# Layer-0 expert-output combine for one token tile moved from the Vector engine to the Scalar and GpSimd engines

A Trainium2 kernel in raw Bass, reviewed for correctness before it was run.

## The reference

~~~python
import math
import jax, jax.numpy as jnp
from jax import lax
import numpy as np
D_MODEL = 1024
BATCH = 1
SEQ = 512
DEPTH = 2
N_MIXERS = 2
RMS_EPS = 1e-6
NEG_INF = -1e30
A_HEADS = 16
A_KV_HEADS = 4
A_HEAD_DIM = D_MODEL // A_HEADS
A_WINDOW = 128
A_BLOCK = 128
A_IN = (A_HEADS + 2 * A_KV_HEADS) * A_HEAD_DIM
B_HEADS = 8
B_HEAD_DIM = D_MODEL // B_HEADS
B_CONV = 4
B_CHUNK = 64
B_IN = 4 * D_MODEL + 4 * B_HEADS
N_GROUPS = 4
EXPERTS_PER_GROUP = 8
N_EXPERTS = N_GROUPS * EXPERTS_PER_GROUP
TOP_K = 2
D_EXPERT = D_MODEL // 4
kernel_name = "hybrid_swa_gdn_hmoe_encoder"
def rmsnorm(x, g):
    xf = x.astype(jnp.float32)
    y = xf * lax.rsqrt(jnp.mean(xf * xf, axis=-1, keepdims=True) + RMS_EPS) * g.astype(jnp.float32)
    return y.astype(x.dtype)
def l2norm(x):
    return x * lax.rsqrt(jnp.sum(x * x, axis=-1, keepdims=True) + RMS_EPS)
def alibi_slopes(n_heads):
    return np.array([2.0 ** (-8.0 * (h + 1) / n_heads) for h in range(n_heads)], np.float32)
def windowed_attention(h, w_in, q_gain, k_gain, sink, w_out):
    B, S, _ = h.shape
    H, G, dh, BLK = A_HEADS, A_KV_HEADS, A_HEAD_DIM, A_BLOCK
    R = H // G
    nb = S // BLK
    proj = h @ w_in
    q, k, v = jnp.split(proj, [H * dh, (H + G) * dh], axis=-1)
    q = rmsnorm(q.reshape(B, S, H, dh), q_gain)
    k = rmsnorm(k.reshape(B, S, G, dh), k_gain)
    v = v.reshape(B, S, G, dh)
    qb = q.reshape(B, nb, BLK, G, R, dh)
    pad = ((0, 0), (BLK, BLK), (0, 0), (0, 0))
    kp = jnp.pad(k, pad).reshape(B, nb + 2, BLK, G, dh)
    vp = jnp.pad(v, pad).reshape(B, nb + 2, BLK, G, dh)
    kw = jnp.concatenate([kp[:, :-2], kp[:, 1:-1], kp[:, 2:]], axis=2)
    vw = jnp.concatenate([vp[:, :-2], vp[:, 1:-1], vp[:, 2:]], axis=2)
    scores = jnp.einsum('bnqgrd,bnkgd->bngrqk', qb, kw,
                        preferred_element_type=jnp.float32) * (dh ** -0.5)
    qi = np.arange(BLK)
    kj = np.arange(3 * BLK)
    dist = np.abs(BLK + qi[:, None] - kj[None, :]).astype(np.float32)
    s_abs = (np.arange(nb)[:, None] - 1) * BLK + kj[None, :]
    mask = (dist <= A_WINDOW)[None] & ((s_abs >= 0) & (s_abs < S))[:, None, :]
    slopes = alibi_slopes(H).reshape(G, R)
    alibi = -slopes[:, :, None, None] * dist[None, None]
    scores = jnp.where(mask[None, :, None, None], scores + alibi[None, None], NEG_INF)
    sink_b = sink.astype(jnp.float32).reshape(1, 1, G, R, 1, 1)
    m = jnp.maximum(jnp.max(scores, axis=-1, keepdims=True), sink_b)
    p = jnp.exp(scores - m)
    attn = p / (jnp.sum(p, axis=-1, keepdims=True) + jnp.exp(sink_b - m))
    out = jnp.einsum('bngrqk,bnkgd->bnqgrd', attn.astype(vw.dtype), vw)
    return out.reshape(B, S, H * dh) @ w_out
def short_conv(u, w):
    K, C = w.shape
    return lax.conv_general_dilated(u, w[:, None, :].astype(u.dtype), window_strides=(1,),
                                    padding=[(K // 2, K - 1 - K // 2)],
                                    dimension_numbers=('NWC', 'WIO', 'NWC'),
                                    feature_group_count=C)
def gated_delta_chunked(q, k, v, g, beta):
    B, H, S, dk = q.shape
    dv = v.shape[-1]
    C = B_CHUNK
    nc = S // C
    q = q * (dk ** -0.5)
    q, k, v = (t.reshape(B, H, nc, C, t.shape[-1]) for t in (q, k, v))
    g = g.reshape(B, H, nc, C)
    beta = beta.reshape(B, H, nc, C)
    gc = jnp.cumsum(g, axis=-1)
    tril = jnp.tril(jnp.ones((C, C), bool))
    strict = jnp.tril(jnp.ones((C, C), bool), -1)
    diff = gc[..., :, None] - gc[..., None, :]
    decay = jnp.where(tril, jnp.exp(jnp.where(tril, diff, 0.0)), 0.0)
    kb = k * beta[..., None]
    L = jnp.where(strict, jnp.einsum('bhnid,bhnjd->bhnij', kb, k) * decay, 0.0)
    a_mat = L + jnp.eye(C, dtype=L.dtype)
    rhs = jnp.concatenate([v * beta[..., None], kb * jnp.exp(gc)[..., None]], axis=-1)
    sol = lax.linalg.triangular_solve(a_mat, rhs, left_side=True, lower=True, unit_diagonal=True)
    u, w = sol[..., :dv], sol[..., dv:]
    intra = jnp.where(tril, jnp.einsum('bhnid,bhnjd->bhnij', q, k) * decay, 0.0)
    q_dec = q * jnp.exp(gc)[..., None]
    k_dec = k * jnp.exp(gc[..., -1:] - gc)[..., None]
    chunk_decay = jnp.exp(gc[..., -1])
    def step(state, xs):
        q_i, k_i, u_i, w_i, a_i, d_i = xs
        v_new = u_i - jnp.einsum('bhck,bhkv->bhcv', w_i, state)
        o_i = jnp.einsum('bhck,bhkv->bhcv', q_i, state) + jnp.einsum('bhcs,bhsv->bhcv', a_i, v_new)
        state = state * d_i[..., None, None] + jnp.einsum('bhck,bhcv->bhkv', k_i, v_new)
        return state, o_i
    xs = tuple(jnp.moveaxis(t, 2, 0) for t in (q_dec, k_dec, u, w, intra, chunk_decay))
    state0 = jnp.zeros((B, H, dk, dv), jnp.float32)
    _, o = lax.scan(step, state0, xs)
    return jnp.moveaxis(o, 0, 2).reshape(B, H, S, dv)
def gated_deltanet(h, w_in, conv_w, a_log, dt_bias, o_gain, w_out):
    B, S, D = h.shape
    H, dk = B_HEADS, B_HEAD_DIM
    proj = h @ w_in
    qkv, z, a, b = jnp.split(proj, [3 * D, 4 * D, 4 * D + 2 * H], axis=-1)
    qkv = jax.nn.silu(short_conv(qkv, conv_w))
    q, k, v = jnp.split(qkv, 3, axis=-1)
    def heads(t):
        return t.reshape(B, S, H, dk).transpose(0, 2, 1, 3).astype(jnp.float32)
    q, k, v = l2norm(heads(q)), l2norm(heads(k)), heads(v)
    a = a.astype(jnp.float32).reshape(B, S, 2, H).transpose(2, 0, 3, 1)
    b = b.astype(jnp.float32).reshape(B, S, 2, H).transpose(2, 0, 3, 1)
    A = jnp.exp(a_log.astype(jnp.float32))[:, None, :, None]
    g = -A * jax.nn.softplus(a + dt_bias.astype(jnp.float32)[:, None, :, None])
    beta = jax.nn.sigmoid(b)
    o_fwd = gated_delta_chunked(q, k, v, g[0], beta[0])
    def flip(t):
        return jnp.flip(t, axis=2)
    o_bwd = flip(gated_delta_chunked(flip(q), flip(k), flip(v), flip(g[1]), flip(beta[1])))
    o = (o_fwd + o_bwd).transpose(0, 2, 1, 3)
    o = rmsnorm(o, o_gain) * jax.nn.silu(z.reshape(B, S, H, dk).astype(jnp.float32))
    return o.reshape(B, S, D).astype(h.dtype) @ w_out
def hierarchical_moe(h, w_group, b_group, w_expert, b_expert, w_gate, w_up, w_down):
    B, S, D = h.shape
    t = h.reshape(B * S, D)
    g_logits = (t @ w_group).astype(jnp.float32) + b_group.astype(jnp.float32)
    g_prob, g_idx = lax.top_k(jax.nn.softmax(g_logits, axis=-1), 1)
    e_logits = ((t @ w_expert).astype(jnp.float32) + b_expert.astype(jnp.float32)
                ).reshape(-1, N_GROUPS, EXPERTS_PER_GROUP)
    e_sel = jnp.take_along_axis(e_logits, g_idx[:, :, None], axis=1)[:, 0]
    e_prob, e_idx = lax.top_k(jax.nn.softmax(e_sel, axis=-1), TOP_K)
    gate = g_prob * e_prob / jnp.sum(e_prob, axis=-1, keepdims=True)
    expert_id = g_idx * EXPERTS_PER_GROUP + e_idx
    combine = jnp.sum(jax.nn.one_hot(expert_id, N_EXPERTS, dtype=jnp.float32) * gate[..., None], axis=1)
    hid = jax.nn.silu(jnp.einsum('td,edf->tef', t, w_gate)) * jnp.einsum('td,edf->tef', t, w_up)
    hid = hid * combine[..., None].astype(hid.dtype)
    return jnp.einsum('tef,efd->td', hid, w_down).reshape(B, S, D)
def setup_inputs(seed: int = 0) -> dict:
    key = jax.random.key(seed)
    ks = jax.random.split(key, 24)
    n_a = (DEPTH + 1) // 2
    n_b = DEPTH // 2
    f32 = jnp.float32
    def nrm(k, shape, fan_in):
        return jax.random.normal(k, shape, f32) * fan_in ** -0.5
    def gain(k, shape):
        return 1.0 + 0.02 * jax.random.normal(k, shape, f32)
    dt = jnp.exp(jax.random.uniform(ks[12], (n_b, 2, B_HEADS), f32, math.log(1e-3), math.log(1e-1)))
    return {
        "x": jax.random.normal(ks[0], (BATCH, SEQ, D_MODEL), f32),
        "norm_mix": gain(ks[1], (DEPTH, D_MODEL)),
        "norm_ffn": gain(ks[2], (DEPTH, D_MODEL)),
        "attn_w_in": nrm(ks[3], (n_a, D_MODEL, A_IN), D_MODEL),
        "attn_q_gain": gain(ks[4], (n_a, A_HEAD_DIM)),
        "attn_k_gain": gain(ks[5], (n_a, A_HEAD_DIM)),
        "attn_sink": 0.5 * jax.random.normal(ks[6], (n_a, A_HEADS), f32),
        "attn_w_out": nrm(ks[7], (n_a, A_HEADS * A_HEAD_DIM, D_MODEL), A_HEADS * A_HEAD_DIM),
        "gdn_w_in": nrm(ks[8], (n_b, D_MODEL, B_IN), D_MODEL),
        "gdn_conv": nrm(ks[9], (n_b, B_CONV, 3 * D_MODEL), B_CONV),
        "gdn_a_log": jnp.log(jax.random.uniform(ks[10], (n_b, 2, B_HEADS), f32, 1.0, 16.0)),
        "gdn_dt_bias": dt + jnp.log(-jnp.expm1(-dt)),
        "gdn_o_gain": gain(ks[11], (n_b, B_HEAD_DIM)),
        "gdn_w_out": nrm(ks[13], (n_b, D_MODEL, D_MODEL), D_MODEL),
        "moe_w_group": nrm(ks[14], (DEPTH, D_MODEL, N_GROUPS), D_MODEL),
        "moe_b_group": 0.01 * jax.random.normal(ks[15], (DEPTH, N_GROUPS), f32),
        "moe_w_expert": nrm(ks[16], (DEPTH, D_MODEL, N_EXPERTS), D_MODEL),
        "moe_b_expert": 0.01 * jax.random.normal(ks[17], (DEPTH, N_EXPERTS), f32),
        "moe_w_gate": nrm(ks[18], (DEPTH, N_EXPERTS, D_MODEL, D_EXPERT), D_MODEL),
        "moe_w_up": nrm(ks[19], (DEPTH, N_EXPERTS, D_MODEL, D_EXPERT), D_MODEL),
        "moe_w_down": nrm(ks[20], (DEPTH, N_EXPERTS, D_EXPERT, D_MODEL), D_EXPERT),
    }
def reference(x, norm_mix, norm_ffn, attn_w_in, attn_q_gain, attn_k_gain, attn_sink, attn_w_out,
              gdn_w_in, gdn_conv, gdn_a_log, gdn_dt_bias, gdn_o_gain, gdn_w_out,
              moe_w_group, moe_b_group, moe_w_expert, moe_b_expert, moe_w_gate, moe_w_up, moe_w_down):
    for i in range(DEPTH):
        h = rmsnorm(x, norm_mix[i])
        j = i // N_MIXERS
        if i % N_MIXERS == 0:
            x = x + windowed_attention(h, attn_w_in[j], attn_q_gain[j], attn_k_gain[j],
                                       attn_sink[j], attn_w_out[j])
        else:
            x = x + gated_deltanet(h, gdn_w_in[j], gdn_conv[j], gdn_a_log[j], gdn_dt_bias[j],
                                   gdn_o_gain[j], gdn_w_out[j])
        h = rmsnorm(x, norm_ffn[i])
        x = x + hierarchical_moe(h, moe_w_group[i], moe_b_group[i], moe_w_expert[i], moe_b_expert[i],
                                 moe_w_gate[i], moe_w_up[i], moe_w_down[i])
    return x
_drawn_inputs = setup_inputs
def setup_inputs(seed=0):
    import zlib
    import numpy as np
    out = dict(_drawn_inputs(seed))
    spreads = {}
    factors = {'attn_k_gain': 2.669, 'gdn_o_gain': 2.962, 'moe_b_group': 2.872, 'attn_sink': 3.303}
    for name, (base, spread) in spreads.items():
        noise = np.random.default_rng([zlib.crc32(name.encode()), seed]).standard_normal(out[name].shape)
        drawn = base * np.exp(spread * noise) if base else spread * noise
        out[name] = __import__('jax').numpy.asarray(drawn.astype(out[name].dtype))
    for name, factor in factors.items():
        out[name] = (out[name] * factor).astype(out[name].dtype)
    return out
~~~

## The kernel before

This version passed the check below.

Parts that the change does not touch are left out, as marked.

~~~python
import numpy as np
import concourse.bass as bass
from concourse import mybir
from concourse.alu_op_type import AluOpType as ALU
from contextlib import ExitStack
F32 = mybir.dt.float32
F32R = mybir.dt.float32r
I32 = mybir.dt.int32
ACT = mybir.ActivationFunctionType
AX = mybir.AxisListType.X
P = 128
D = 1024
SEQ = 512
TT = SEQ // P
KC = D // P
EPS = 1e-6
PANEL = 512
A_HEADS, A_KV, A_DH = 16, 4, 64
A_IN = (A_HEADS + 2 * A_KV) * A_DH
BAND = 3 * P
SCORES = 12
FAR = 1e32
B_HEADS, B_DK = 8, 128
B_IN = 4 * D + 4 * B_HEADS
GROUPS, PER_GROUP = 4, 8
EXPERTS = GROUPS * PER_GROUP
F = D // 4
FC = F // P
SLOTS = 64
HALF = D // 2
PASSES = -(-SEQ // SLOTS)
ROWS = PASSES * SLOTS
NOBODY = 60000
RING = 3
AHEAD = 4
EARLY = 2
SLOT = (2 * KC * F) + FC * D
REPEL = -1e30
def build(nc, ap, out):
    ctx = ExitStack()
    with ctx:
        def sb(name, shape, dt=F32):
            return ctx.enter_context(nc.sbuf_tensor(name, shape, dt))
        def sem(name):
            return ctx.enter_context(nc.semaphore(name))
        def dram(name, shape):
            return nc.dram_tensor(name, shape, F32, kind="Internal").ap()
# ... lines 48 to 51 left out
        SHARED = (("ht", [P, KC, SEQ]), ("gain", [P, 2, D]), ("ring", [P, RING, SLOT]), ("arena", [P, 18432]))
        with ExitStack() as scope:
            ht, gain, ring, arena = [scope.enter_context(nc.sbuf_tensor(n, shape, F32)) for n, shape in SHARED]
# ... lines 55 to 64 left out
        bank = [ctx.enter_context(nc.psum_tensor(f"bank{i}", [P, PANEL], F32)) for i in range(8)]
# ... lines 66 to 83 left out
        GU_SLOTS, DN_SLOTS = 7, 8
# ... lines 85 to 87 left out
        PANELS_A = 5
        PAIR = 2 * KC * PANEL
        flat_ring = [v[:, :, :].rearrange("p r n -> p (r n)") for v in (ring, ring_r)]
        Q_AT = 17408 - 4096
        gain2 = arena[:, 17408:18432]
        SPLIT = (0, 1, 3, 4)
# ... lines 94 to 114 left out
        GB = PANELS_A
        PANELS = list(range(GB + 10))
        LOW_BY = {n: "pool" if GB < n < GB + 7 else "dve" for n in PANELS}
# ... lines 118 to 132 left out
        def split_gained_high(act, n, quarters=range(4)):
            for q in quarters:
                if q == 0:
                    act.wait_ge(panel_full[n % 2], 16 * (n // 2 + 1))
                for c in (2 * q, 2 * q + 1):
                    last = act.activation(panel(n, True, True)[:, c, :], panel(n)[:, c, :], ACT.Copy,
                                          scale=o_gain[:, c:c + 1])
                last.then_inc(panel_high, 1)
        def split_gained_low(dve, n, quarters=range(4)):
# ... lines 142 to 152 left out
        GU = 2 * KC * F
        ARENA_SLOT = 8960
        DN = FC * D
# ... lines 156 to 164 left out
        GU_LATE, DN_LATE = 3, 2
        GU_OF = [e % GU_SLOTS for e in range(EXPERTS - 4)] + [0, 3, 4, 5]
        DN_OF = [e % DN_SLOTS for e in range(EXPERTS - 1)] + [0]
# ... lines 168 to 176 left out
        CONSTS_IN, GDN_CONSTS_IN = 16 * 13, 16 * 25
# ... lines 178 to 182 left out
        TPN = [0, 2, 3, 5]
# ... lines 184 to 250 left out
        back = sem("back_sum")
        x_kept, x_again = sem("x_kept"), sem("x_again")
        def project_back_pe(pe, k, n, tpk):
            for half in range(2):
# ... lines 255 to 341 left out
        a = {n: sem("a_" + n) for n in (
            "proj", "proj_free", "squares", "sums", "roots", "unit", "qk_turned", "qk_copied",
            "scores", "biased", "bias", "negmax", "weights", "sink_less", "sink_w", "w_turned", "w_act", "w_dve",
            "values", "heads")}
        IN_ORDER = [2, 0, 1]
        UNITS_A, PAIRS_A = TT * A_HEADS, A_HEADS // 2
# ... lines 348 to 361 left out
        def attention_pe(pe):
# ... lines 363 to 384 left out
            for m in range(4, 8):
                turn_qk(pe, m)
            for k in range(UNITS_A // 2 + 6):
                pair = (2 * k, 2 * k + 1)
                if pair[0] < UNITS_A:
                    pe.wait_ge(a["qk_copied"], 5 + pair_of(pair[0]))
                    if k:
                        pe.wait_ge(a["biased"], 2 * k - 1)
                    else:
                        pe.wait_ge(a["proj_free"], 8)
                    for u in pair:
                        head, n = head_of(u), block_of(u)
                        bs, o = blocks(n), A_DH * (head % 2)
# ... lines 398 to 400 left out
                for u in (2 * k - 8, 2 * k - 7):
                    if 0 <= u < UNITS_A:
                        pe.wait_ge(a["weights"], u + 1)
                        if u >= 2:
# ... lines 405 to 409 left out
                for u in (2 * k - 10, 2 * k - 9):
                    if 0 <= u < UNITS_A:
                        hp, head, keys = pair_of(u), head_of(u), blocks(block_of(u))
                        pe.wait_ge(a["w_dve" if u % 2 else "w_act"], u // 2 + 1)
# ... lines 414 to 437 left out
        def attention_act(act):
# ... lines 439 to 455 left out
            for i in range(2):
                for t in range(TT):
                    evacuate(i, t)
            for G in range(UNITS_A // 4 + 2):
                for n in range(4):
                    u = 4 * G + n
# ... lines 462 to 465 left out
                    u -= 4
                    if 0 <= u < UNITS_A:
                        if n == 0:
                            act.wait_ge(a["negmax"], G)
                        s = s_ring[:, u % SCORES, 0:len(blocks(block_of(u))) * P]
                        act.activation(s, s, ACT.Exp, bias=top[:, 1, u:u + 1],
# ... lines 472 to 485 left out
        def attention_dve(dve, o):
# ... lines 487 to 526 left out
            dve.tensor_scalar(sink_neg, sink, -1.0, None, ALU.mult)
            for G in range(UNITS_A // 4 + 3):
                for n in range(4):
                    u = 4 * G + n
                    if u < UNITS_A:
                        head, w = head_of(u), len(blocks(block_of(u))) * P
                        at = P if block_of(u) == 0 else 0
# ... lines 534 to 538 left out
                        dve.tensor_tensor_reduce(out=s_ring[:, u % SCORES, 0:w], in0=bank[u % 3][:, 0:w],
                                                 in1=bias_of(head)[:, at:at + w], scale=1.0, scalar=-3e38,
                                                 op0=ALU.add, op1=ALU.max,
                                                 accum_out=top[:, 0, u:u + 1]).then_inc(a["biased"], 1)
                    if G >= 2 and u % 2 and u - 8 < UNITS_A:
                        copy_weights(dve, u - 8, "w_dve", dve.tensor_copy)
                    if n == 2 and G < 4:
# ... lines 546 to 552 left out
                if 3 <= G < 11:
                    split_low(dve, 3 + (G - 3) // 4, ((G - 3) % 4,))
                if 4 * G < UNITS_A:
                    hp, four = G // 2, slice(4 * G, 4 * G + 4)
                    dve.wait_ge(a["biased"], 4 * G + 4)
                    dve.scalar_tensor_tensor(
                        out=by_block(top[:, 1, four]), in0=by_block(top[:, 0, four]), scalar=-1.0,
                        in1=sink_neg[:, 2 * hp:2 * hp + 2].unsqueeze(1).to_broadcast([P, 2, 2]),
                        op0=ALU.mult, op1=ALU.min).then_inc(a["negmax"], 1)
                    if G % 2:
                        eight = slice(8 * hp, 8 * hp + 8)
                        dve.wait_ge(a["negmax"], G + 1)
                        dve.tensor_tensor(by_block(row_sum[:, 1, eight]), by_block(top[:, 1, eight]),
                                          sink[:, 2 * hp:2 * hp + 2].unsqueeze(1).to_broadcast([P, TT, 2]),
# ... lines 567 to 603 left out
        DIRS, LEVELS = 2, 7
        TOP, HB = LEVELS - 1, P // 2
        SIDES = (slice(0, HB), slice(HB, P))
        MASKS = 7
        MASKS_AT = 15360
# ... lines 609 to 674 left out
        y_out = ml.take(RING, HALF)
        y_in = [cut(2 * D * t, 2, D) for t in range(TT)]
        ml.at = 2 * D * TT
        logits = ml.take(TT, GROUPS + EXPERTS)
        oh_g = ml.take(TT, GROUPS)
        oh = ml.take(2, TT, EXPERTS)
        stat = ml.take(16, TT)
        g_exp = ml.take(TT, GROUPS)
        revs = ml.take(EXPERTS)
# ... lines 684 to 707 left out
        PER = dict(most=1, stored=16 * TT, routed=TT, logits=TT, pool_c=1, dve=2, exp_g=1, exp_e=1, onehots=1,
                   ranks=1, pos=1, placed=2 * TT, lists=1, idx=1, combined=TT)
        PER.update({n: EXPERTS for n in ("st", "turned", "xgt", "up", "silu", "hidden", "hid_turned", "hid_t",
                                         "y_sum", "y_copied")})
        s = {n: sem("moe_" + n) for n in PER}
        xg_full = [sem(f"xg_full{i}") for i in range(AHEAD)]
        y_stored = [sem(f"y_stored{i}") for i in range(RING)]
        y_back = x_in
        y_sent = x_in + gu_full[0:TT]
        Y_SENT = [16 + 32] * TT + [2 * 32 * GU_OF.count(i) for i in range(TT)]
        pick = dict(made=a["bias"], rows=a["sink_less"], kept=a["sink_w"])
        PICK = dict(made=A_HEADS, rows=PAIRS_A, kept=PAIRS_A)
# ... lines 720 to 813 left out
        LATE_DMA, LATE_WEIGHTS, LATE_STEPS, LATE = 16 * 4, 16 * 3, 11, EXPERTS * (PASSES - 1)
        STEP = dict(indices=2, turned=3, copied=4, gate_up=5, silu=6, hidden=7, hid_turned=8, hid_t=9, y=10,
# ... lines 816 to 938 left out
        def moe_act(act, l):
            act.wait_ge(s["dve"], 1 + l * PER["dve"])
            act.activation(g_exp, g_exp, ACT.Exp).then_inc(s["exp_g"], 1)
            act.wait_ge(s["dve"], 2 + l * PER["dve"])
            act.activation(stat[:, 6, :], stat[:, 5, :], ACT.Exp).then_inc(s["exp_e"], 1)
            act.wait_ge(s["idx"], 1 + l * PER["idx"])
            act.wait_ge(s["pool_c"], 1 + l * PER["pool_c"])
# ... lines 946 to 964 left out
        def moe_dve(dve, l, o):
# ... lines 966 to 968 left out
            def first_max(src, n, col, dst):
                o.step(dve.tensor_reduce(stat[:, col, :], src, AX, ALU.max))
                kk = key[:, :, 0:n]
                o.step(dve.tensor_tensor(kk, src, bc(stat[:, col, :], n), ALU.is_equal))
                o.step(dve.tensor_tensor(kk, kk, revs[:, 0:n].unsqueeze(1).to_broadcast([P, TT, n]), ALU.mult))
                o.step(dve.tensor_reduce(stat[:, 15, :], kk, AX, ALU.max))
                o.step(dve.tensor_tensor(dst, kk, bc(stat[:, 15, :], n), ALU.is_equal))
            dve.wait_ge(s["pool_c"], 1 + l * PER["pool_c"])
            dve.wait_ge(s["logits"], TT * (l + 1))
            first_max(lg, GROUPS, 0, oh_g)
            dve.tensor_tensor(g_exp, lg, bc(stat[:, 0, :], GROUPS), ALU.subtract).then_inc(s["dve"], 1)
            o.step(dve.tensor_scalar(oh_g, oh_g, -1.0, -REPEL, ALU.add, ALU.mult))
            e4 = "p t (g e) -> p t g e"
# ... lines 982 to 988 left out
            dve.tensor_tensor(oh_sum, oh[:, 0], oh[:, 1], ALU.add).then_inc(s["onehots"], 1)
            dve.tensor_tensor(stat[:, 5, :], stat[:, 2, :], stat[:, 1, :], ALU.subtract).then_inc(s["dve"], 1)
            for k in range(2):
                dve.tensor_tensor(entries[:, k].rearrange("p t (w e) -> p t w e", w=2),
# ... lines 993 to 1005 left out
                                      ).then_inc(s["placed"], 1)
            dve.wait_ge(s["placed"], (l + 1) * PER["placed"])
            for k in range(2):
                last = dve.tensor_tensor(picks[k].rearrange("p t (e n) -> p t e n", e=EARLY),
                                         at_slot[:, k, :, 0:SLOTS].unsqueeze(2).to_broadcast([P, TT, EARLY, SLOTS]),
                                         oh[:, k, :, 0:EARLY].unsqueeze(3).to_broadcast([P, TT, EARLY, SLOTS]),
                                         ALU.mult)
            o.step(last)
            dve.tensor_tensor(picks[0], picks[0], picks[1], ALU.add).then_inc(pick["made"], 1)
            o.step(dve.tensor_reduce(most_f, bank[1][:, TT * EXPERTS:(TT + 1) * EXPERTS], AX, ALU.max))
            dve.tensor_copy(most_i[:, :], most_f).then_inc(s["most"], 1)
            dve.wait_ge(s["lists"], 1 + l * PER["lists"])
            for w in range(2):
                last = dve.tensor_scalar(idx_i[:, w, :], bank[2][:, w * EXPERTS:(w + 1) * EXPERTS],
                                         first_of[:, w:w + 1], None, ALU.add)
            last.then_inc(s["idx"], 1)
            dve.wait_ge(pick["rows"], PICK["rows"] + 1 + l)
            dve.tensor_copy(xg[:, 0, HALF:D], pick_bank(1)[:, :]).then_inc(pick["kept"], 1)
            for k in range(2):
                last = dve.tensor_tensor(masked[:, k], oh[:, k], base.unsqueeze(1).to_broadcast([P, TT, EXPERTS]),
                                         ALU.mult)
            o.step(last)
            o.step(dve.tensor_reduce(pos_f.rearrange("p k t -> p (k t)"), masked.rearrange("p k t e -> p (k t) e"),
                                     AX, ALU.add))
            o.step(dve.tensor_tensor(pos_f, pos_f, rank_f, ALU.add))
            dve.tensor_copy(pos_i[:, :, :], pos_f).then_inc(s["pos"], 1)
            dve.wait_ge(s["exp_g"], 1 + l * PER["exp_g"])
            dve.wait_ge(s["exp_e"], 1 + l * PER["exp_e"])
            o.step(dve.tensor_reduce(stat[:, 7, :], g_exp, AX, ALU.add))
            o.step(dve.tensor_scalar(stat[:, 8, :], stat[:, 6, :], 1.0, None, ALU.add))
            o.step(dve.tensor_tensor(stat[:, 9, :], stat[:, 7, :], stat[:, 8, :], ALU.mult))
            o.step(dve.reciprocal(stat[:, 10, :], stat[:, 9, :]))
            o.step(dve.tensor_tensor(stat[:, 11, :], stat[:, 10, :], stat[:, 6, :], ALU.mult))
            def take_y(e):
                dve.wait_ge(s["y_sum"], e + 1 + l * PER["y_sum"])
                if e >= RING or l:
                    dve.wait_ge(y_stored[e % RING], 16 * (slot_uses(l, e % RING) + e // RING))
                dve.tensor_copy(y_out[:, e % RING, :], bank[3][:, :]).then_inc(s["y_copied"], 1)
            for e in range(EXPERTS):
                dve.wait_ge(s["silu"], e + 1 + l * PER["silu"])
                dve.tensor_tensor(hidden[:, e % RING, :], gated, bank[1][:, P:2 * P], ALU.mult
                                  ).then_inc(s["hidden"], 1)
                if e:
                    take_y(e - 1)
                dve.wait_ge(s["hid_turned"], e + 1 + l * PER["hid_turned"])
                dve.tensor_copy(hidden_t[:, e % RING, :], bank[2][:, 0:P]).then_inc(s["hid_t"], 1)
            take_y(EXPERTS - 1)
            def late(e, j, after):
                after(dma=2)
                dve.tensor_copy(idx_st[0:SLOTS, 0, :], late_f[0:SLOTS, :]).then_inc(late_step[l], 1)
                dve.tensor_scalar(idx_st[SLOTS:P, 0, :], late_f[SLOTS:P, :], 1.0, None, ALU.add
                                  ).then_inc(late_step[l], 1)
                after("silu")
                dve.tensor_tensor(hidden[:, 0, :], gated, bank[1][:, P:2 * P], ALU.mult).then_inc(late_step[l], 1)
                after("hid_turned")
                dve.tensor_copy(hidden_t[:, 0, :], bank[2][:, 0:P]).then_inc(late_step[l], 1)
                after("y")
                dve.tensor_copy(y_out[:, 0, :], bank[3][:, :]).then_inc(late_step[l], 1)
            late_passes(dve, l, None, late)
        def combine_best(dve, t, o):
            if t == 0:
                dve.wait_ge(x_again, 16 * TT)
            dve.wait_ge(y_back[t], 16 + 32)
            o.step(dve.scalar_tensor_tensor(out=x[:, t, :], in0=y_in[t][:, 0, :],
                                            scalar=stat[:, 10, t:t + 1], in1=x[:, t, :],
                                            op0=ALU.mult, op1=ALU.add))
        def combine_second(dve, t):
            dve.scalar_tensor_tensor(out=x[:, t, :], in0=y_in[t][:, 1, :],
                                     scalar=stat[:, 11, t:t + 1], in1=x[:, t, :],
                                     op0=ALU.mult, op1=ALU.add).then_inc(s["combined"], 1)
        def finish_dve(dve, o):
            dve.wait_ge(x_again, 16 * TT * 2)
            for k in range(2):
                for t in range(TT):
                    dve.wait_ge(y_sent[TT * k + t], Y_SENT[TT * k + t] + 16)
                    for c in (slice(0, D),) if (k, t) != (1, TT - 1) else (slice(0, HALF), slice(HALF, D)):
                        last = dve.scalar_tensor_tensor(out=x[:, t, c], in0=y_in[t][:, k, c],
                                                        scalar=stat[:, 10 + k, t:t + 1], in1=x[:, t, c],
                                                        op0=ALU.mult, op1=ALU.add)
                        if k:
                            last.then_inc(s["combined"], 1)
                        elif t == TT - 1:
                            o.step(last)
        def send_out(sp):
            for i in range(RING):
                sp.wait_ge(y_stored[i], 16 * slot_uses(2, i))
            for k in range(2):
                for t in range(TT):
                    r0 = k * SEQ + t * P
                    sp.dma_start(y_in[t][:, k, :], y_rows[1].rearrange("(r h) n -> r (h n)", h=2)[r0:r0 + P, :]
                                 ).then_inc(y_sent[TT * k + t], 16)
            for t in range(TT):
                halves = (slice(0, D),) if t < TT - 1 else (slice(0, HALF), slice(HALF, D))
                for i, c in enumerate(halves):
                    sp.wait_ge(s["combined"], TT + t + 1 + i)
                    sp.dma_start(out[0, t * P:(t + 1) * P, c], x[:, t, c]).then_inc(const_in, 16)
            sp.wait_ge(const_in, GDN_CONSTS_IN + 16 * (TT + 1))
        def read_back(sp, l):
            for i in range(RING):
                sp.wait_ge(y_stored[i], 16 * slot_uses(l + 1, i))
            for t in range(TT):
                for k in range(2):
                    r0 = k * SEQ + t * P
                    sp.dma_start(y_in[t][:, k, :], y_rows[l].rearrange("(r h) n -> r (h n)", h=2)[r0:r0 + P, :]
                                 ).then_inc(y_back[t], 16)
        def rows(w):
            return w.rearrange("(p c) n -> p c n", c=KC)
        HH, HALVES = 4, B_HEADS // 4
        CONV = 4
        CHANNELS = 3 * D // P
        gl = Layout()
        q_tr = gl.take(HH, SEQ)
        k_tr = gl.take(HH, SEQ)
        k_tok = gl.take(HH, TT, P)
        v_tok2 = gl.take(HH, TT, P)
        z_gate = cut(0, TT, D)
        ab_parts = arena_r[:, 12800:12800 + 2 * KC * 4 * B_HEADS].rearrange("p (w c n) -> p w c n", w=2, c=KC)
        state = gl.take(DIRS, HH * P)
        at0 = gl.at
        lm, lt_side = [[gl.take(HH, HB) for _ in range(2)] for _ in range(2)]
        w_buf, r_even = [[gl.take(HH, P) for _ in range(2)] for _ in range(2)]
        r_odd, s_low = [[gl.take(HH, HB) for _ in range(2)] for _ in range(2)]
        s_buf, st_buf = [[gl.take(HH, P) for _ in range(2)] for _ in range(2)]
        def sides_of(v, part=0):
            return flat_view(v)[:, part * HH * HB:(part + 1) * HH * HB].rearrange("p (h n) -> p h n", h=HH)
        w_low, top_sum = [[sides_of(v, part) for v in w_buf] for part in range(2)]
        st_of = [[sides_of(v, part) for v in st_buf] for part in range(2)]
        r_one = [r_odd, [sides_of(v, 1) for v in r_even]]
        def r_of(p, l):
            return r_one[p % 2] if l % 2 else [sides_of(v) for v in r_even]
        rhs_in, solved, q_part, e_own = w_buf, r_even, st_buf, st_buf
        ab_t = flat_view(st_buf[0])[0:4 * B_HEADS, :]
        def kept(hf, at):
            at = (GB + hf) % 2 * PAIR + at * HH * P
            return flat_ring[0][:, at:at + HH * P].rearrange("p (h n) -> p h n", h=HH)
        def a_kept(hf, c, d):
            return kept(hf, 2 * c + d)
        def m_kept(hf, c):
            return kept(hf, 2 * TT + c)
        def inverse_of(hf, d):
            return kept(hf, 3 * TT + d)
# ... lines 1147 to 1169 left out
        NB = DIRS * B_HEADS
# ... lines 1171 to 1178 left out
        TAPS, OSQ, OSS, ORS = 12, 12, 12, 12
        def chunk(t, d):
            return t if d == 0 else TT - 1 - t
        PAIRED = ((0, TT - 1), (1, TT - 2))
# ... lines 1183 to 1224 left out
        UNITS = list(units())
        QUARTERS = [(), (0, 1), (2, 3), ()]
# ... lines 1227 to 1316 left out
        def to_tokens_pe(pe, unit):
            U = unit[0]
# ... lines 1319 to 1454 left out
        def gdn_act(act):
            for hf in range(HALVES):
                for unit in UNITS[12 * hf:12 * hf + 12]:
                    U = unit[0]
# ... lines 1459 to 1464 left out
                    if U >= 2:
                        act.wait_ge(g["silu"], U - 1)
                    act.activation(conv_acc[:, U % 2, :], bank[U % 4][:, :], ACT.Copy, scale=tap(2, unit)
                                   ).then_inc(g["u"], 1)
                    if U % 12 >= 1:
# ... lines 1470 to 1534 left out
        def channels_act(act, unit):
# ... lines 1536 to 1538 left out
            act.wait_ge(g["tc"], V + 1)
            act.activation((k_tr if w else q_tr)[:, h, :], bank[6 + U % 2][:, :], ACT.Copy,
                           scale=1.0 if w else B_DK ** -0.5).then_inc(g["kt"], 1)
        def exps_act(act, n, banks):
            hf, c = n // 4, chunk_of(n)
# ... lines 1544 to 1558 left out
        def inverse_act(act, p):
            first = p % 2 == 0
            for l in range(1, LEVELS):
                if l < TOP:
                    for slot in range(2):
                        act.wait_ge(g["r"], at_level(p, l, slot))
                        if l >= 2:
                            act.wait_ge(g["rb"], below_top(p, l - 1, slot))
                        act.activation(flat(r_of(p, l + 1)[slot]), flat(r_of(p, l)[slot]), ACT.Copy,
                                       scale=stay[:, l:l + 1]).then_inc(g["ra"], 1)
                for slot in range(2):
                    if l >= 2:
                        act.wait_ge(g["t"], at_level(p, l - 1, slot))
                        act.copy(flat(st_of[p % 2][slot]), bank[3 * slot + 2][:, 0:HH * HB]).then_inc(g["se"], 1)
                if l < TOP:
                    for slot in range(2):
                        act.activation(flat(s_low[slot]), flat(r_of(p, l)[slot]), ACT.Copy,
                                       scale=move[:, l:l + 1]).then_inc(g["rb"], 1)
                    if first and l == 1:
                        exps_act(act, 2 * p + 3, (6, 7))
# ... lines 1579 to 1592 left out
        def scan_act(act, hf, n):
            if n:
                for d in range(DIRS):
# ... lines 1596 to 1599 left out
                    for h in range(HH):
                        head = hf * HH + h
                        dst = hn[:, c, head * P:(head + 1) * P] if n == 1 else q_part[d][:, h, :]
                        last = act.activation(dst, bank[4 * d + 1][:, h * P:(h + 1) * P], ACT.Copy,
                                              scale=one("eg", c, hf, d, h))
                    last.then_inc(g["qc"], 1)
            for d in range(DIRS):
# ... lines 1607 to 1729 left out
        def gdn_dve(dve, o):
# ... lines 1731 to 1733 left out
            for hf in range(HALVES):
                for unit in UNITS[12 * hf:12 * hf + 12]:
                    U = unit[0]
# ... lines 1737 to 1941 left out
        def moe_sync(sp, l):
# ... lines 1943 to 1971 left out
            for t in range(TT):
                sp.dma_start(x[:, t, :], x_rows[l][t * P:(t + 1) * P, :]).then_inc(x_again, 16)
            def late(e, j, after):
                after()
# ... lines 1976 to 1988 left out
                                  ap[name].rearrange("a d -> d a")).then_inc(const_in, 16)
            for l in range(2):
                sp.dma_start(router[:, l, :, 0:GROUPS], rows(ap["moe_w_group"][l])).then_inc(const_in, 16)
                sp.dma_start(router[:, l, :, GROUPS:], rows(ap["moe_w_expert"][l])).then_inc(const_in, 16)
                sp.dma_start(router_b[:, l, 0:GROUPS], ap["moe_b_group"][l:l + 1, :].to_broadcast([P, GROUPS])
                              ).then_inc(const_in, 16)
                sp.dma_start(router_b[:, l, GROUPS:], ap["moe_b_expert"][l:l + 1, :].to_broadcast([P, EXPERTS])
                              ).then_inc(const_in, 16)
        @block.sync
        def _(sp):
            for t in range(TT):
                sp.dma_start(x[:, t, :], ap["x"][0, t * P:(t + 1) * P, :]).then_inc(x_in[t], 16)
            for i, j in enumerate(IN_ORDER):
                load_panel(sp, i, rows(ap["attn_w_in"][0])[:, :, j * PANEL:(j + 1) * PANEL],
                           (a["proj"], 4) if i == 2 else None)
                if i == 1:
                    load_constants(sp)
            for j in range(2):
                load_panel(sp, 3 + j, rows(ap["attn_w_out"][0])[:, :, j * PANEL:(j + 1) * PANEL],
                           (a["proj"], 4 * j + 8))
                if j == 0:
                    sp.wait_ge(const_in, CONSTS_IN)
                    loads_gdn(sp)
            moe_first(sp, 0)
            moe_sync(sp, 0)
            w_in, w_out = rows(ap["gdn_w_in"][0]), rows(ap["gdn_w_out"][0])
            used = [(s["up"], 27), (s["y_sum"], 32)] + [(g["proj"], 4), (g["proj"], 8), (g["av"], 8), (g["proj"], 16)]
            for i in range(6):
                at = (i % 3) * D + (i // 3) * PANEL
                load_panel(sp, GB + i, w_in[:, :, at:at + PANEL], used[i])
                if i == 0:
                    read_back(sp, 0)
            for i in range(2):
                at = 3 * D + i * PANEL
                load_panel(sp, GB + 6 + i, w_in[:, :, at:at + PANEL], ((g["proj"], 20), (g["av"], 16))[i])
            moe_first(sp, 1)
            for i in range(2):
                load_panel(sp, GB + 8 + i, w_out[:, :, i * PANEL:(i + 1) * PANEL],
                           (g["zp"], 4 * i + 4))
            sp.dma_start(gain[:, 0, :], ap["norm_ffn"][1:2, :].to_broadcast([P, D])).then_inc(gain_in[1], 16)
            moe_sync(sp, 1)
            send_out(sp)
        @block.gpsimd
        def _(pool):
            o = Order(pool, chain["pool"])
            pool.memset(ident[:, :], 0.0)
            pool.memset(mhalf[:, :], -0.5)
            pool.memset(upper[:, :], 1.0)
            pool.memset(ones[:, :], 1.0)
            pool.iota(dist, [[-1, BAND]], base=P, channel_multiplier=1, allow_small_or_imprecise_dtypes=True)
            last = pool.memset(nobody[:, :], float(NOBODY))
            o.step(last)
            pool.affine_select(out=ident[:, :], in_=ident[:, :], compare_op=ALU.not_equal, fill=1.0, base=0,
                               pattern=[[-1, P]], channel_multiplier=1).then_inc(consts, 1)
            pool.affine_select(out=upper[:, :], in_=upper[:, :], compare_op=ALU.is_gt, fill=0.0, base=0,
                               pattern=[[1, P]], channel_multiplier=-1).then_inc(consts, 1)
            for t in range(TT):
                norm_root(pool, 0, t)
            pool.wait_ge(chain["dve"], 1)
            o.step(pool.affine_select(out=dist, in_=dist, compare_op=ALU.is_ge, fill=FAR, base=0,
                                      pattern=[[1, BAND]], channel_multiplier=-1))
            o.step(pool.affine_select(out=dist, in_=dist, compare_op=ALU.is_ge, fill=FAR, base=2 * P,
                                      pattern=[[-1, BAND]], channel_multiplier=1))
            attention_pool(pool)
            pool.wait_ge(a["heads"], PAIRS_A)
            masks_pool(pool, o)
            moe_constants(pool, 0, o)
            moe_pool(pool, 0, o)
            for t in range(TT):
                norm_root(pool, 2, t)
            gdn_pool(pool, o)
            moe_constants(pool, 1, o)
            moe_pool(pool, 1, o)
        @block.scalar
        def _(act):
            act.dma_start(gain[:, 0, :], ap["norm_mix"][0:1, :].to_broadcast([P, D])).then_inc(gain_in[0], 16)
            for t in range(TT):
                act.wait_ge(x_in[t], 16)
                square_rows(act, t)
            turn_act(act, 0, 0)
            split_high(act, 0, (0,))
            turn_act(act, 0, 1)
            split_high(act, 0, (1, 2, 3))
            turn_act(act, 0, 2)
            turn_act(act, 0, 3)
            act.wait_ge(const_in, CONSTS_IN)
            attention_act(act)
            act.wait_ge(a["heads"], PAIRS_A)
            for t in range(TT):
                turn_act(act, 1, t)
            project_back_act(act, 0, 1)
            moe_act(act, 0)
            act.wait_ge(s["y_sum"], EXPERTS)
            act.wait_ge(const_in, GDN_CONSTS_IN)
            act.copy(ab_parts[:, 0, :, :], ab_w[:, :, :]).then_inc(g["split"], 1)
            split_high(act, GB)
            for pair in range(2):
                for t in (2 * pair, 2 * pair + 1):
                    act.wait_ge(s["combined"], t + 1)
                    square_rows(act, t)
                for t in (2 * pair, 2 * pair + 1):
                    turn_act(act, 3, t)
            gdn_act(act)
            project_back_act(act, 1, 4)
            moe_act(act, 1)
        @block.tensor
        def _(pe):
            pe.wait_ge(consts, 2)
            for t in range(2):
                pe.wait_ge(ln["rows"], t + 1)
                turn_pe(pe, 0, t)
            attention_pe(pe)
            pe.wait_ge(a["heads"], PAIRS_A)
            for t in range(TT):
                turn_pe(pe, 1, t)
            project_back_pe(pe, 0, 3, 1)
            moe_pe(pe, 0)
            for t in range(2):
                pe.wait_ge(ln["rows"], 2 * TT + t + 1)
                turn_pe(pe, 3, t)
            for t in range(2):
                turned(pe, 3, t)
            for U in range(2):
                first_unit_half(pe, U)
            pe.wait_ge(ln["rows"], 2 * TT + 3)
            turn_pe(pe, 3, 2)
            first_unit_half(pe, 2)
            pe.wait_ge(ln["rows"], 2 * TT + 4)
            turn_pe(pe, 3, 3)
            first_unit_half(pe, 3)
            gdn_pe(pe)
            project_back_pe(pe, 1, GB + 8, 4)
            moe_pe(pe, 1)
        @block.vector
        def _(dve):
            o = Order(dve, chain["dve"])
            dve.wait_ge(chain["pool"], 1)
            norm_dve(dve, 0, 0)
            norm_dve(dve, 0, 1)
            turn_dve(dve, 0, 0)
            split_low(dve, 0, (0,))
            norm_dve(dve, 0, 2)
            split_low(dve, 0, (1,))
            turn_dve(dve, 0, 1)
            split_low(dve, 0, (2, 3))
            norm_dve(dve, 0, 3)
            turn_dve(dve, 0, 2)
            turn_dve(dve, 0, 3)
            dve.wait_ge(const_in, CONSTS_IN)
            attention_dve(dve, o)
            for t in range(TT):
                turn_dve(dve, 1, t)
            masks_dve(dve, o)
            project_back_dve(dve, 0, 1)
            moe_dve(dve, 0, o)
            dve.wait_ge(g["split"], 1)
            dve.tensor_tensor(ab_parts[:, 1, :, :], ab_w[:, :, :], ab_parts[:, 0, :, :].bitcast(F32), ALU.subtract
                              ).then_inc(g["split"], 1)
            split_low(dve, GB)
            for t in range(2):
                combine_best(dve, t, o)
                combine_second(dve, t)
            norm_dve(dve, 2, 0)
            combine_best(dve, 2, o)
            norm_dve(dve, 2, 1)
            turn_dve(dve, 3, 0)
            combine_second(dve, 2)
            turn_dve(dve, 3, 1)
            combine_best(dve, 3, o)
            combine_second(dve, 3)
            norm_dve(dve, 2, 2)
            norm_dve(dve, 2, 3)
            turn_dve(dve, 3, 2)
            turn_dve(dve, 3, 3)
            gdn_dve(dve, o)
            project_back_dve(dve, 1, 4)
            moe_dve(dve, 1, o)
            finish_dve(dve, o)
_OUT = ((1, SEQ, D), "float32")
def kernel(**inputs):
    import concourse.bacc as bacc
    from concourse.bass_utils import run_bass_kernel_spmd
    nc = bacc.Bacc("TRN2", target_bir_lowering=False, num_devices=1, dynamic_dma_scratch_size=8192)
    arrays, aps = {}, {}
    for name, value in inputs.items():
        value = np.ascontiguousarray(value)
        arrays["in_" + name] = value
        aps[name] = nc.dram_tensor("in_" + name, value.shape, mybir.dt.from_np(value.dtype),
                                   kind="ExternalInput").ap()
    out = nc.dram_tensor("out_0", _OUT[0], F32, kind="ExternalOutput").ap()
    build(nc, aps, out)
    done = run_bass_kernel_spmd(nc, [arrays], core_ids=[0])
    return done.results[0]["out_0"]
~~~

## The change

After the first MoE layer, the Vector engine adds two gated expert rows into `x` for every token tile and also runs the norms that follow. The change takes tile 2 off that engine: ScalarE scales the two gathered rows in place by their gates, and GpSimd adds them to `x` between its norm roots. Completion still counts on `s["combined"]`, and ScalarE waits for all four tiles before it squares tiles 2 and 3. The handoff between ScalarE and GpSimd reuses the attention semaphore `negmax` from its final count.

~~~diff
--- before.py
+++ after.py
@@ -1072,8 +1072,21 @@
         def combine_second(dve, t):
             dve.scalar_tensor_tensor(out=x[:, t, :], in0=y_in[t][:, 1, :],
                                      scalar=stat[:, 11, t:t + 1], in1=x[:, t, :],
                                      op0=ALU.mult, op1=ALU.add).then_inc(s["combined"], 1)
+        scaled, SCALED = a["negmax"], UNITS_A // 4
+        TERMS_TILE = 2
+        def scale_terms(act, t):
+            act.wait_ge(y_back[t], 16 + 32)
+            for k in range(2):
+                act.activation(y_in[t][:, k, :], y_in[t][:, k, :], ACT.Copy, scale=stat[:, 10 + k, t:t + 1]
+                               ).then_inc(scaled, 1)
+        def combine_scaled(pool, t, o):
+            pool.wait_ge(x_again, 16 * TT)
+            pool.wait_ge(scaled, SCALED + 1)
+            o.step(pool.tensor_tensor(x[:, t, :], x[:, t, :], y_in[t][:, 0, :], ALU.add))
+            pool.wait_ge(scaled, SCALED + 2)
+            pool.tensor_tensor(x[:, t, :], x[:, t, :], y_in[t][:, 1, :], ALU.add).then_inc(s["combined"], 1)
         def finish_dve(dve, o):
             dve.wait_ge(x_again, 16 * TT * 2)
             for k in range(2):
                 for t in range(TT):
@@ -2055,8 +2068,10 @@
             moe_constants(pool, 0, o)
             moe_pool(pool, 0, o)
             for t in range(TT):
                 norm_root(pool, 2, t)
+                if t == 1:
+                    combine_scaled(pool, TERMS_TILE, o)
             gdn_pool(pool, o)
             moe_constants(pool, 1, o)
             moe_pool(pool, 1, o)
         @block.scalar
@@ -2083,10 +2098,12 @@
             act.copy(ab_parts[:, 0, :, :], ab_w[:, :, :]).then_inc(g["split"], 1)
             split_high(act, GB)
             for pair in range(2):
                 for t in (2 * pair, 2 * pair + 1):
-                    act.wait_ge(s["combined"], t + 1)
+                    act.wait_ge(s["combined"], t + 1 if pair == 0 else TT)
                     square_rows(act, t)
+                if pair == 0:
+                    scale_terms(act, TERMS_TILE)
                 for t in (2 * pair, 2 * pair + 1):
                     turn_act(act, 3, t)
             gdn_act(act)
             project_back_act(act, 1, 4)
@@ -2148,12 +2165,10 @@
             for t in range(2):
                 combine_best(dve, t, o)
                 combine_second(dve, t)
             norm_dve(dve, 2, 0)
-            combine_best(dve, 2, o)
             norm_dve(dve, 2, 1)
             turn_dve(dve, 3, 0)
-            combine_second(dve, 2)
             turn_dve(dve, 3, 1)
             combine_best(dve, 3, o)
             combine_second(dve, 3)
             norm_dve(dve, 2, 2)
~~~

## The check

The check is the build for the chip, then a run in the instruction-level simulator with its race detector on. The run must end, and the outputs must be finite and agree with the reference within bounds. The ways it can end:

A. it passes
B. a data race: two accesses to the same memory (SBUF, PSUM or DRAM) that nothing orders, a PSUM bank conflict among them
C. a semaphore race: a wait that different increments can meet, or an increment or clear that is not ordered with a wait and can change what the wait sees
D. deadlock or hang: instructions wait on each other for ever, whether the build finds the cycle, the simulator stops, or the run times out
E. NaN or inf turns up in an output or on the way
F. wrong values: finite, but they differ from the reference by more than the check allows
G. a read of memory that was never written or still holds another tile's data, or an access out of bounds
H. the build refuses the kernel: no space, an operand or instruction that the hardware rules do not allow, or a check of the builder such as low-precision accumulation
I. the chip stops the program with an error

## The review, before the run

**The handoff semaphore carries old counts.** `scaled, SCALED = a["negmax"], UNITS_A // 4`.
- `UNITS_A` is 4 × 16 = 64. DVE raises `negmax` once per G under `if 4 * G < UNITS_A`, which gives 16 increments, equal to `SCALED`.
- ScalarE's attention waits end at G = 16 and DVE's end at 16, so none needs 17.
- `scale_terms` raises it to 17 and 18, one per `k`, and GpSimd waits for those in turn. ScalarE itself waited for 16 first, so a DVE increment cannot supply 17.

**`combined` now has two producers.** DVE raises it for tiles 0, 1 and 3, and GpSimd for tile 2.
- ScalarE waits for 1, 2, then 4 and 4. The old wait for 3 would have been ambiguous, and `t + 1 if pair == 0 else TT` removes it.
- GpSimd cannot supply the 1 or the 2. Its adds wait on `scaled`, which ScalarE raises only after `square_rows` of tile 1, past its own wait for 2.
- DVE's tile 3 increment follows its first two in program order.
- Four needs all four increments. `send_out` starts at 5, so later totals are unchanged.

**`x[:, 2, :]`.**
- The reload by DMA is covered by `pool.wait_ge(x_again, 16 * TT)`: four DMAs of 16, and layer 1's come much later.
- The two GpSimd adds are a read-after-write on one engine. `o.step` on the first orders them, in the same pattern as `combine_best`.
- Readers: `square_rows` waits for `combined` at 4. `norm_dve(dve, 2, 2)` follows through the root that GpSimd makes from that square.
- DVE touches only tiles 0, 1 and 3 meanwhile, which are disjoint bytes.

**`y_in[2]` (arena columns 4096 to 6143).**
- ScalarE waits `y_back[t], 16 + 32`: 16 from the first load of `x`, then two DMAs of 16, so both rows have landed.
- The scale is in place and elementwise. GpSimd reads row 0 after 17 and row 1 after 18, so ScalarE's write of row 1 beside GpSimd's read of row 0 is disjoint.
- The next owner is `k_tok`, also at 4096. It needs whole projected units, hence tile 2's normalised rows, hence both engines' accesses finished.

**Gates.** DVE writes `stat[:, 10]` and `stat[:, 11]` under `o.step` before any combine, and ScalarE has seen `combined` at 2. `stat` lies at 8608 to 8671, inside GDN's later `state`; writes of `state` belong to the scan, which depends on tile 2.

**Removed DVE work.** `combine_best(dve, 2, o)` also waited on DVE's chain. `norm_dve` and `turn_dve` already run back to back elsewhere (`norm_dve(dve, 0, 0)` then `norm_dve(dve, 0, 1)`; `turn_dve(dve, 0, 2)` then `turn_dve(dve, 0, 3)`), so neither relied on that step. The visible cross-engine chain waits are for 1, at the start.

**Deadlock.**
- GpSimd's combine needs roots 0 and 1 and the ScalarE scales.
- The scales need the DMAs and `combined` at 2.
- ScalarE's wait for 4 needs DVE past `turn_dve(dve, 3, 1)`, which needs PE's turns of tiles 0 and 1. ScalarE issues its own `turn_act` for those before it waits.
- PE's half units use the first GDN panel, which ScalarE and DVE split, so GpSimd's delay does not close a cycle.

**Legality and numerics.** `ACT.Copy` with a per-partition scale is already used with `o_gain`. GpSimd touches only SBUF, as the Trainium skill's "GPSIMD Engine Reference" requires. A separately rounded fp32 product would change at most last bits.

**Least trusted place.** The omitted lines: another user of `a["negmax"]`, another wait for `combined` at 3, a chain count used across engines, or a later rebinding of `scaled`. Nothing visible suggests any of these.

Chances: A 88%, B 3%, C 4%, D 2%, E 0.5%, F 1%, G 0.5%, H 1%, I 0%.

Forecast: A

## The result

The version passed the check. It also gave the right result on a Trainium2 chip.

## An earlier try

An earlier version of this change failed with a data race:

~~~text
RaceCondition: Single-core race (core 0)
READ(arena) without proper synchronization with prior op WRITE(arena) which is Pool instruction #326, but this READ is only synchronized with Pool instructions through #325.
Prior Instruction I-1475 :  PL TensorTensor wait:S[a_unit]>=13 out=[dt.float32@arena_set+18240:[[18432, 128], [1, 8]]] in=[dt.float32@arena_set+18208:[[18432, 128], [1, 8]], dt.float32@mhalf_set:[[32, 128], [1, 8]]] op=AluOpType.pow  update:S[a_roots]++1
Current Instruction I-13075 : DVE TensorTensor wait:S[a_roots]>=13 out=[dt.float32@hn_set:[[4096, 128], [1, 1024]]] in=[dt.float32@hn_set:[[4096, 128], [1, 1024]], dt.float32@arena_set+18240:[[18432, 128], [1, 8], [0, 128]]] op=AluOpType.mult  update:S[dve_chain]++1
~~~

From that version to this one:

~~~diff
--- before.py
+++ after.py
@@ -1067,19 +1067,19 @@
                 dve.wait_ge(x_again, 16 * TT)
             dve.wait_ge(y_back[t], 16 + 32)
             o.step(dve.scalar_tensor_tensor(out=x[:, t, :], in0=y_in[t][:, 0, :],
                                             scalar=stat[:, 10, t:t + 1], in1=x[:, t, :],
                                             op0=ALU.mult, op1=ALU.add))
         def combine_second(dve, t):
             dve.scalar_tensor_tensor(out=x[:, t, :], in0=y_in[t][:, 1, :],
                                      scalar=stat[:, 11, t:t + 1], in1=x[:, t, :],
                                      op0=ALU.mult, op1=ALU.add).then_inc(s["combined"], 1)
-        scaled, SCALED = a["roots"], 12
+        scaled, SCALED = a["negmax"], UNITS_A // 4
         TERMS_TILE = 2
         def scale_terms(act, t):
             act.wait_ge(y_back[t], 16 + 32)
             for k in range(2):
                 act.activation(y_in[t][:, k, :], y_in[t][:, k, :], ACT.Copy, scale=stat[:, 10 + k, t:t + 1]
                                ).then_inc(scaled, 1)
         def combine_scaled(pool, t, o):
             pool.wait_ge(x_again, 16 * TT)
             pool.wait_ge(scaled, SCALED + 1)
~~~

## Which parts matter

Each of these was run through the same check:

- the change without its part at lines 2059 to 2059 (from `gdn_pool(pool, o)`) of the kernel before: deadlocked ("DeadlockException: Deadlock detected! / simulate(): machine quiescent with 34 timeline(s) still parked — deadlock: /   core 0 I-1095: parked on SemWait { wait: SyncWait { sync_type: semaphore, id: 129, ant_name: Some("norm_mean"), wait_mode: sem_ge_imm, wait_value: Some(11), wait_reg: None }, receive_overhead_ns: 35 }")
- the change without its part at lines 2087 to 2089 (from `act.wait_ge(s["combined"], t + 1)`) of the kernel before: deadlocked ("DeadlockException: Deadlock detected! / simulate(): machine quiescent with 20 timeline(s) still parked — deadlock: /   core 0 I-1096: parked on SemWait { wait: SyncWait { sync_type: semaphore, id: 155, ant_name: Some("a_negmax"), wait_mode: sem_ge_imm, wait_value: Some(17), wait_reg: None }, receive_overhead_ns: 35 }")

## Why

**The handoff semaphore.** `scaled, SCALED = a["negmax"], UNITS_A // 4` starts from an old count. `UNITS_A` is 64, and in the printed lines DVE raises `negmax` once per G under `if 4 * G < UNITS_A`, so attention ends at 16. The largest attention waits printed are also 16. ScalarE's two scales raise it to 17 and 18, and GpSimd waits for exactly those with `SCALED + 1` and `SCALED + 2`.

The earlier try had the same structure with `a["roots"], 12`. There the base count was not enough, because a later phase goes on counting. The report shows a DVE instruction with `wait:S[a_roots]>=13` that needs a Pool write with `update:S[a_roots]++1`. ScalarE's two increments had already taken the count to 13 and 14, so the wait could pass without that Pool write. The detector called it a data race on `arena`, although the mistake was the choice of semaphore. Only that choice differs between the two versions, so these two runs decide the point.

**Two producers of `combined`.** DVE raises it for tiles 0, 1 and 3, GpSimd for tile 2. The waits for 1 and 2 can only be met by DVE: GpSimd first needs 17, which ScalarE raises after its own wait for 2. For the other tiles ScalarE waits with `t + 1 if pair == 0 else TT`, and 4 needs all four increments. With the old wait for 3, DVE's tile 3 could have let ScalarE square tile 2 before GpSimd had finished it. That slip alone was not run.

**Place in GpSimd's order.** `combine_scaled` stands after `norm_root(pool, 2, 1)` and before `norm_root(pool, 2, 2)`. Without it the run deadlocked, with a wait on `norm_mean` for 11 parked. In code order, ScalarE passes its first two squares and stops at the wait for 4, while DVE supplies only three increments. GpSimd, past roots 0 and 1, comes to the root of tile 2. The parked 11 fits that root, which needs a square ScalarE never reaches; the body of `norm_root` is left out, so this is an inference. Moving the combine behind the whole loop would close the same circle (not run).

**ScalarE's part.** Without that part the run deadlocked on `a_negmax` for 17. GpSimd stands at `pool.wait_ge(scaled, SCALED + 1)` after root 1, and in the printed code that remains nothing raises the count past 16. This removal took away `scale_terms` and the wait for `TT` together, so it proves the need for the first only.

**Data.** `pool.wait_ge(x_again, 16 * TT)` covers the reload of `x`. `act.wait_ge(y_back[t], 16 + 32)` covers both gathered rows. `o.step` orders GpSimd's second add behind its first. GpSimd may read row 0 while ScalarE scales row 1, but those bytes are disjoint. The passing run with the race detector on agrees.

**Not settled.** No run removed `o.step`, the `x_again` wait or the removal of DVE's two tile 2 calls by itself. No timing is shown, so whether the move saves time is open.

## On a chip

This version also gave the right result on a Trainium2 chip, so the result is not left to the simulator alone; that rests on the result shown. Speed stays open: the Trainium skill's "GPSIMD Engine Reference" gives two-input elementwise work there as about twice as slow as on VectorE, and its "SBUF" page says GpSimd shares a port pair with VectorE under an exclusive lock, but no timing is shown.

## The review in hindsight

The forecast was right. The deciding step was to count `negmax` to 16 and see that only ScalarE can supply 17 and 18, then to count `combined` as 1, 2, 4, 4 with two producers. It also placed its doubt well: "another user of `a["negmax"]`" is the kind of fault that broke the earlier try with `a["roots"]`, where a later phase still counted on the semaphore.

Its deadlock paragraph traced what ScalarE and GpSimd need from each other, and both deadlocked removals agree with it.

One small weakness is real. That `k_tok` "needs whole projected units" and that writes of `state` "belong to the scan" were stated flatly, although the lines that fill them are left out. They were sound guesses that the passing run bears out, and should have been marked as inferences.

## What to carry to other kernels

Before reusing an old semaphore for a new handoff, check its final count and also every later wait on it: a base of 12 on `roots` still raced because a later phase waited for 13. Such a slip can be reported as a data race far from the changed lines, on bytes the change never touches (here other columns of the same `arena`). When one counter gains a second producer, wait only for values that a single set of increments can reach, such as the full total. When work moves to another engine, place it before the first instruction of that engine that depends on its result; with the GpSimd part left out here, the run deadlocked; the part in a later place was not run.
